# A change to a kernel

A Trainium2 kernel in Tile. Each change is traced through the code before it is run; then its result is given, and at the end why.

## The inputs

From the reference program:

~~~python
D_MODEL = 1024
BATCH = 1
SEQ = 1024
DEPTH = 2
GRID_W = 64
CTX_LEN = 256
D_FF = 4 * D_MODEL
NORM_EPS = 1e-6
ROPE_THETA = 10000.0
Q_BLOCK = 128
N_MOD = 6
MLA_HEADS = 8
MLA_Q_RANK = 256
MLA_KV_RANK = 128
MLA_NOPE = 64
MLA_ROPE = 32
MLA_V = 64
ML_HEADS = 4
ML_DK = 128
ML_DV = 128
ML_CONV = 3
ML_CHUNK = 128
ML_F_BIAS_LO = 3.0
ML_F_BIAS_HI = 6.0
GQA_HEADS = 8
GQA_KV_HEADS = 2
GQA_GROUP = GQA_HEADS // GQA_KV_HEADS
GQA_DH = 128
N_GATES = 4 * ML_HEADS
EVEN_WIDTHS = (MLA_Q_RANK, MLA_KV_RANK, MLA_ROPE, 2 * ML_HEADS * ML_DK, ML_HEADS * ML_DV, ML_HEADS * ML_DV, N_GATES)
EVEN_SPLITS = tuple(int(s) for s in np.cumsum(EVEN_WIDTHS)[:-1])
EVEN_IN = sum(EVEN_WIDTHS)
EVEN_MIX = MLA_HEADS * MLA_V + ML_HEADS * ML_DV
ODD_SPLITS = (GQA_HEADS * GQA_DH, (GQA_HEADS + GQA_KV_HEADS) * GQA_DH)
ODD_IN = (GQA_HEADS + 2 * GQA_KV_HEADS) * GQA_DH
ODD_MIX = GQA_HEADS * GQA_DH
kernel_name = 'hybrid_mla_mlstm_gqa_dit_block'
_first_inputs = setup_inputs
~~~

The reference program's inputs, by name, type and shape:

~~~text
x: float32 [1, 1024, 1024]
c: float32 [1, 1024]
ctx: float32 [1, 256, 1024]
c_ctx: float32 [1024]
l0_ada_w: float32 [1024, 6144]
l0_ada_b: float32 [6144]
l0_norm1: float32 [1024]
l0_w_in: float32 [1024, 2480]
l0_mla_q_norm: float32 [256]
l0_mla_w_uq: float32 [256, 768]
l0_mla_kv_norm: float32 [128]
l0_mla_w_ukv: float32 [128, 1024]
l0_ml_conv: float32 [3, 1024]
l0_ml_gate_b: float32 [16]
l0_ml_head_norm: float32 [512]
l0_w_out: float32 [1024, 1024]
l0_norm2: float32 [1024]
l0_w1: float32 [1024, 4096]
l0_w2: float32 [4096, 1024]
l1_ada_w: float32 [1024, 6144]
l1_ada_b: float32 [6144]
l1_norm1: float32 [1024]
l1_w_in: float32 [1024, 1536]
l1_q_norm: float32 [128]
l1_k_norm: float32 [128]
l1_w_out: float32 [1024, 1024]
l1_norm2: float32 [1024]
l1_w1: float32 [1024, 4096]
l1_w2: float32 [4096, 1024]
final_norm: float32 [1024]
~~~

## The kernel

This version passes the check below. Parts that the changes do not touch are left out, as marked.

~~~python
import math
from contextlib import ExitStack
import numpy as np
import concourse.bass as bass
import concourse.tile as tile
from concourse import mybir
from concourse._compat import with_exitstack
F32 = mybir.dt.float32
F32R = mybir.dt.float32r
AF = mybir.ActivationFunctionType
OP = mybir.AluOpType
AX = mybir.AxisListType
PSUM = bass.MemoryType.PSUM
DRAM = bass.MemoryType.DRAM
P = 128
# ... lines 16 to 19 left out
T = CTX + SEQ
NTT = T // P
# ... lines 22 to 39 left out
def body(ctx: ExitStack, tc: tile.TileContext, a, out, dbg=None, mark=lambda label: None):
    nc = tc.nc
    act, dve, pool, pe = nc.scalar, nc.vector, nc.gpsimd, nc.tensor
    def load(dst, src):
        nc.sync.dma_start(dst, src)
    def dump(name, ap):
        if dbg is not None and name in dbg:
            pool.dma_start(dbg[name], ap)
    consts = ctx.enter_context(tc.tile_pool(name="consts", bufs=1))
    dram = ctx.enter_context(tc.tile_pool(name="dram", bufs=1, space=DRAM))
    actp = ctx.enter_context(tc.tile_pool(name="actp", bufs=1, reuse_waits="tile"))
    ident = consts.tile([P, P], F32, name="ident")
    load(ident, a["ident"])
# ... lines 53 to 73 left out
        pe.matmul(ps, whi, xhi, start=start, stop=False)
        pe.matmul(ps, whi, xlo, start=False, stop=False)
        pe.matmul(ps, wlo, xhi, start=False, stop=stop)
    def split_w(raw, hi, lo, eng_hi=act, eng_lo=pool):
        if eng_hi is act:
            act.copy(hi, raw)
        else:
            eng_hi.tensor_copy(hi, raw)
        eng_lo.tensor_tensor(lo, raw, hi.bitcast(F32), op=OP.subtract)
    def adaln(*args, **kw):
        for _ in adaln_steps(*args, **kw):
            pass
    def adaln_small(L, g, psp, tmpp):
        w = a[f"l{L}_ada_w"]
        ps = psp.tile([P, 512], F32, name="ps_ada", tag="N", bufs=2)
        for k in range(KT):
            raw = [tmpp.tile([P, 512], F32, name="ada_raw", tag=t, bufs=n)
                   for t, n in (("sq", 2), ("sq", 2), ("acc", 1), ("rs", 1))]
            for j in range(4):
                load(raw[j], w[k * P:(k + 1) * P, g * 2048 + j * 512:g * 2048 + (j + 1) * 512])
            yield
            for j in range(4):
                pe.matmul(ps[32 * j:32 * j + 32, :], cs[:, k, :], raw[j], start=(k == 0), stop=(k == KT - 1))
        adaln_end(L, g, ps, psp.tile([P, 4, P], F32, name="pt_ada", tag="N", bufs=2), tmpp, "sq")
        yield
    def adaln_steps(L, g, rawp, psp, tmpp, ptag, araw=None, stag="ada_sb"):
        w = a[f"l{L}_ada_w"]
# ... lines 101 to 108 stand in the diff
                              start=(k == 0), stop=(k == KT - 1))
            yield
        adaln_end(L, g, ps, psp.tile([P, 4, P], F32, name="pt_ada", tag=ptag), tmpp, stag)
    def adaln_first(rawp, psp):
        w = a["l0_ada_w"].rearrange("p (w e c) -> p w e c", w=6, e=2)
        raws = {}
        def fetch(e, k):
            raws[e, k] = rawp.tile([P, 2, 512], F32, name="ada_raw", tag="ada_raw")
            load(raws[e, k], w[k * P:(k + 1) * P, 0:2, e, :])
        def mm(e, k, ps):
            for j in range(4):
                pe.matmul(ps[32 * j:32 * j + 32, :], cs[:, k, :], raws[e, k][:, j // 2, (j % 2) * 256:(j % 2) * 256 + 256],
                          start=(k == 0), stop=(k == KT - 1))
        def end(e, ps):
            sb = rawp.tile([P, 1024], F32, name="ada_sb", tag="ada_raw")[:, 0:256]
            act.copy(sb, ps)
            pt = psp.tile([P, 2, P], F32, name="pt_ada", tag="ada")
            for i in range(2):
                pe.transpose(pt[:, i, :], sb[:, i * P:(i + 1) * P], ident)
            ptv = pt.rearrange("p i (w q c) -> p w q i c", w=2, q=2)
# ... lines 129 to 132 left out
            for r in (1, 0):
# ... lines 134 to 137 left out
                dve.scalar_tensor_tensor(t[:, r, o:o + 4], m[:, 8 + o:12 + o], 1.0, V("l0_norm1")[:, o:o + 4],
                                         op0=OP.add, op1=OP.mult)
        return fetch, mm, end
    def adaln_end(L, g, ps, pt, tmpp, stag):
        sb = (tmpp.tile([P, 1024], F32, name="ada_sb", tag=stag)[:, 0:512] if stag == "ada_raw"
              else tmpp.tile([P, 512], F32, name="ada_sb", tag=stag, bufs=2))
        act.copy(sb, ps)
        for i in range(4):
            pe.transpose(pt[:, i, :], sb[:, i * P:(i + 1) * P], ident)
        ptv = pt.rearrange("p i (j c) -> p j i c", j=4)
# ... lines 148 to 152 left out
    def coef(L, which):
        gname, ci = (f"l{L}_norm1", 1) if which == 1 else (f"l{L}_norm2", 4)
        t = consts.tile([P, 2, 8], F32, name=f"coef{L}{which}")
        for r in range(2):
            dve.scalar_tensor_tensor(t[:, r, :], mods[L][:, r, ci * 8:ci * 8 + 8], 1.0, V(gname),
                                     op0=OP.add, op1=OP.mult)
# ... lines 159 to 168 left out
    class Slots:
        def __init__(self):
            self.n = {"w_hi": 0, "w_lo": 0}
        def tile(self, shape, dt, name, tag):
            u = self.n[tag] % 2
            self.n[tag] += 1
            return actp.tile(shape, dt, name=name, tag=f"act_{tag[2:]}{u}0")
    def split_half(src, hi, lo, rawp, eng_lo=pool):
        raw = rawp.tile([P, 512], F32, name="raw", tag="raw")
        n = 1
        for d in src.shape[1:]:
            n *= d
        r = raw[:, :n]
        if len(src.shape) == 3:
            r = r.rearrange("p (k c) -> p k c", k=src.shape[1])
        load(r, src)
        split_w(r, hi, lo, eng_lo=eng_lo)
    def load_wmov(src, c0, n, wp, rawp, pairs=(0, 1, 2, 3), got=None):
        sv = src.rearrange("(k p) c -> p k c", p=P)
        his, los = got if got is not None else ([], [])
        for j in pairs:
            hi = wp.tile([P, 2, 512], F32R, name="w_hi", tag="w_hi")
            lo = wp.tile([P, 2, 512], F32R, name="w_lo", tag="w_lo")
            for i in range(2):
                split_half(sv[:, 2 * j + i, c0:c0 + n], hi[:, i, :n], lo[:, i, :n], rawp, eng_lo=pool if i else dve)
            his.append(hi)
            los.append(lo)
        return his, los
    def load_w256(src, c0, wp, rawp):
        sv = src.rearrange("(k p) c -> p k c", p=P)
        his, los = [], []
        for j in range(2):
            hi = wp.tile([P, 4, 256], F32R, name="w_hi", tag="w_hi")
            lo = wp.tile([P, 4, 256], F32R, name="w_lo", tag="w_lo")
            for i in range(2):
                ks = slice(2 * i, 2 * i + 2)
                split_half(sv[:, 4 * j + 2 * i:4 * j + 2 * i + 2, c0:c0 + 256], hi[:, ks, :], lo[:, ks, :], rawp,
                           eng_lo=pool if i else dve)
            his.append(hi)
            los.append(lo)
        return his, los
    def load_wsta(src, wp, rawp, eng_lo=None):
        hi = wp.tile([P, KT, P], F32R, name="w_hi", tag="w_hi")
        lo = wp.tile([P, KT, P], F32R, name="w_lo", tag="w_lo")
        for i in range(2):
            ks = slice(4 * i, 4 * i + 4)
            split_half(src[:, ks, :], hi[:, ks, :], lo[:, ks, :], rawp, eng_lo=eng_lo or (pool if i else dve))
        return hi, lo
    def rsqrt(y, v, w):
        act.activation(y, v, AF.Ln)
        act.activation(y, y, AF.Exp, scale=-0.5)
        dve.tensor_tensor(w, y, y, op=OP.mult)
        dve.scalar_tensor_tensor(w, v, -0.5, w, op0=OP.mult, op1=OP.mult)
        dve.scalar_tensor_tensor(y, w, 1.5, y, op0=OP.add, op1=OP.mult)
    def rstd_small(y, ss, n, pool_):
        v = pool_.tile(list(ss.shape), F32, name="rsv")
        w = pool_.tile(list(ss.shape), F32, name="rsw")
        dve.tensor_scalar(v, ss, 1.0 / n, EPS, op0=OP.mult, op1=OP.add)
        rsqrt(y, v, w)
    def rstd_block(xk, n, psp, tmpp, ptag="N", adder=dve):
# ... lines 229 to 237 left out
        ps = psp.tile([P, 512], F32, name="ps_sum", tag=ptag)
# ... lines 239 to 242 left out
        act.activation(v[:, :n], ps[:, :n], AF.Identity, bias=epsc, scale=1.0 / D)
        rsqrt(rs[:, :n], v[:, :n], w[:, :n])
        return rs
    class Norm:
# ... lines 247 to 249 left out
        def sq(self, k):
# ... lines 251 to 253 left out
            if self.adder is pe:
                self.squares(1)
                self.sqs.append((k, sq))
# ... lines 257 to 264 left out
        def squares(self, most):
            while self.sqs and most:
                k, sq = self.sqs.pop(0)
# ... lines 268 to 271 left out
        def total(self):
            n, tmpp = self.n, self.tmpp
            if self.adder is pe:
# ... lines 275 to 282 left out
            act.activation(v[:, :n], ps[:, :n], AF.Identity, bias=epsc, scale=1.0 / D)
            rsqrt(self.rs[:, :n], v[:, :n], w[:, :n])
        def out(self, k, t0, cA, cB, A, lo_eng=dve):
# ... lines 286 to 288 left out
            dve.scalar_tensor_tensor(u[:, :n], self.xk(k), cA[:, k:k + 1], self.rs[:, :n], op0=OP.mult, op1=OP.mult)
            act.activation(hi, u[:, :n], AF.Identity, bias=cB[:, k:k + 1])
            if lo_eng is dve:
                dve.scalar_tensor_tensor(lo, u[:, :n], cB[:, k:k + 1], hi.bitcast(F32), op0=OP.add, op1=OP.subtract)
            else:
                act.activation(u[:, :n], u[:, :n], AF.Identity, bias=cB[:, k:k + 1])
                pool.tensor_tensor(lo, u[:, :n], hi.bitcast(F32), op=OP.subtract)
    class Queue:
        def __init__(self):
            self.q = []
        def put(self, *fns):
            self.q.extend(fns)
        def step(self, n=1):
            for _ in range(min(n, len(self.q))):
                self.q.pop(0)()
        def drain(self):
            self.step(len(self.q))
    class Act:
        def __init__(self, what, halves=(0, 1), blks=(0, 1, 2)):
            self.h = {}
            for u in halves:
                for b in blks:
                    for part in ("hi", "lo"):
                        self.h[part, u, b] = actp.tile([P, 4, BLK_ALL[b][1]], F32R, name=f"{what}_{part}{u}{b}",
                                                       tag=f"act_{part}{u}{b}")
        def at(self, part, k, t0, n):
            b = blk_of(t0)
            o = t0 - BLK_ALL[b][0]
            t = self.h[part, k // 4, b]
            assert o + n <= BLK_ALL[b][1]
            return t[:, k % 4, o:o + n]
        def hi(self, k, t0, n):
            return self.at("hi", k, t0, n)
        def lo(self, k, t0, n):
            return self.at("lo", k, t0, n)
        def half(self, part, u, t0, n):
            b = blk_of(t0)
            o = t0 - BLK_ALL[b][0]
            return self.h[part, u, b][:, :, o:o + n]
    def dump_act(name, A):
        if dbg is not None and name in dbg:
# ... lines 330 to 339 left out
    H1 = Act("hA")
    mid = ExitStack()
    lv = mid.enter_context(tc.tile_pool(name="lv", bufs=1, side="right", reuse_waits="tile"))
# ... lines 343 to 346 left out
    misc = lv.tile([P, NTT, 416], F32, name="misc")
# ... lines 348 to 352 left out
    psp = sm.enter_context(tc.tile_pool(name="psP", bufs=3, space=PSUM, reuse_waits="tile"))
    def p_misc(tts):
        for tt in tts:
            ps = psp.tile([P, 512], F32, name="ps_m", tag="A")
            token_proj(H1, tt, w_misc, ps[:, :432])
            act.copy(misc[:, tt, :], ps[:, :416])
            act.copy(gat[:, tt, :], ps[:, 416:432])
    with ExitStack() as s:
        rawp = s.enter_context(tc.tile_pool(name="ada_rawp", bufs=8, reuse_waits="tile"))
# ... lines 362 to 379 left out
        fetch, mm, end = adaln_first(rawp, nps)
# ... lines 381 to 386 left out
        ps = [nps.tile([P, 256], F32, name="ps_ada", tag="ada") for e in range(2)]
# ... lines 388 to 392 left out
        nm.append(x_norm(1))
# ... lines 394 to 406 left out
        nm.append(x_norm(2))
        mark("p_misc")
        for i in range(4):
            p_misc((2 * i,))
            if i < 3:
                nm[i + 2].total()
                if i < 2:
                    nm.append(x_norm(i + 3))
# ... lines 415 to 419 left out
    with ExitStack() as s:
        s.enter_context(sm)
        tmpp = s.enter_context(tc.tile_pool(name="w0tmp", bufs=2, reuse_waits="tile"))
# ... lines 423 to 437 left out
        for c0 in range(0, NTT, 4):
# ... lines 439 to 441 left out
            for i in range(n):
                pe.transpose(pf[:, i, :], gpad[:, c0 + i, :], ident)
                pe.transpose(pb[:, i, :], gpad[:, SIG[c0 + i], :], jmat)
            sl = slice(c0 * P, (c0 + n) * P)
            pfv = pf.rearrange("p i t -> p (i t)")[:, :n * P]
            pbv = pb.rearrange("p i t -> p (i t)")[:, :n * P]
            act.copy(GI[0:4, sl], pfv[0:4])
            dve.tensor_copy(GF[0:4, sl], pfv[64:68])
            act.copy(GI[32:36, sl], pbv[32:36])
# ... lines 451 to 459 left out
        dve.scalar_tensor_tensor(t1, GF, -1.0, GF, op0=OP.mult, op1=OP.min)
# ... lines 461 to 465 left out
        dve.scalar_tensor_tensor(GF, GF, 0.0, t1, op0=OP.min, op1=OP.subtract)
# ... lines 467 to 470 left out
        dve.tensor_tensor_scan(b, reset, GF, 0.0, op0=OP.mult, op1=OP.add)
# ... lines 472 to 476 left out
        dve.tensor_tensor(QA[0:64, :], gi, b, op=OP.subtract)
        dve.tensor_tensor(b, b, mx[:, 1:T + 1], op=OP.subtract)
        act.copy(QA[64:128, :], b)
        act.activation(QB[0:64, :], mx[:, 1:T + 1], AF.Exp, scale=-1.0)
        mprev = ch(mx[:, 0:T])[:, :, 0:1]
        nMe = ch(b)[:, :, P - 1:P]
        dve.tensor_tensor(ch(t1), ch(b), mprev.to_broadcast([64, NTT, P]), op=OP.add)
        act.activation(QB[64:128, :], t1, AF.Exp, bias=lnsc[0:64])
        dve.tensor_tensor(ch(GF), ch(QA[0:64, :]), nMe.to_broadcast([64, NTT, P]), op=OP.add)
# ... lines 486 to 490 left out
        selv = ident[0:64, 0:64].rearrange("p (a b) -> p a b", b=32)[:, :, 0:4]
        for c in range(NTT):
            dve.tensor_scalar(d2[:, c], selv, d1[:, c, :], None, op0=OP.mult)
# ... lines 494 to 499 left out
        for c in range(NTT):
            pq = gps.tile([P, 3, P], F32, name="pq", tag="pf")
            for i, q in enumerate((QA, QB, GI)):
                pe.transpose(pq[:, i, :], q[:, c * P:(c + 1) * P], ident)
            for d in range(2):
                src = pq.rearrange("p i (u w) -> p i u w", u=2)[:, :, :, 32 * d:32 * d + 4]
                dst = (col[:, 0, c] if d == 0 else colb[:, c]).rearrange("p (i u) h -> p i u h", u=2)
                dve.tensor_copy(dst, src)
# ... lines 508 to 510 left out
        for d in range(2):
# ... lines 512 to 514 left out
            pe.transpose(pr[0:80, :], cr, ident)
            rw = gp.tile([P, P], F32, name="rows", bufs=2)
            act.copy(rw[0:80, :], pr[0:80, :])
# ... lines 518 to 521 left out
        for tt in range(NTT):
            for i, (c0, n) in enumerate(((0, 256), (256, 128))):
                sq = lp.tile([P, 256], F32, name="msq", bufs=2)
                act.activation(sq[:, :n], misc[:, tt, c0:c0 + n], AF.Square, accum_out=lst[:, tt, i:i + 1])
        for i, n in enumerate((256, 128)):
            rstd_small(lrs[:, :, i], lst[:, :, i], n, lp)
        for tt in range(NTT):
            for i, (c0, n) in enumerate(((0, 256), (256, 128))):
                mv = misc[:, tt, c0:c0 + n]
                dve.tensor_scalar(mv, mv, lrs[:, tt, i:i + 1], None, op0=OP.mult)
        ckt = lp.tile([P, 2, NTT, 16], F32, name="ckt", bufs=1)
        load(ckt, a["tab_kpe"])
        x0, x1 = misc[:, :, 384:400], misc[:, :, 400:416]
        kt_ = [lp.tile([P, NTT, 16], F32, name=f"kpt{i}", bufs=1) for i in range(4)]
        for i, (xx, c) in enumerate(((x0, 0), (x1, 1), (x1, 0), (x0, 1))):
            pool.tensor_tensor(kt_[i], xx, ckt[:, c], op=OP.mult)
        pool.tensor_tensor(x0, kt_[0], kt_[1], op=OP.subtract)
# ... lines 539 to 542 left out
        load(hn, a["l0_ml_head_norm"].rearrange("(o f) -> o f", o=1).to_broadcast([P, 512]))
        for tt in range(NTT):
# ... lines 545 to 548 left out
            dve.tensor_tensor(og, og, hn, op=OP.mult)
# ... lines 550 to 557 left out
    with ExitStack() as s:
        psp = s.enter_context(tc.tile_pool(name="psP2", bufs=3, space=PSUM, reuse_waits="tile"))
        tmpp = s.enter_context(tc.tile_pool(name="w0tmp2", bufs=1, reuse_waits="tile"))
        mark("p_qk")
        cvo = VEC["conv"][0]
        for ft in range(8):
            fhi, flo = load_wsta(a["w0_qk"][ft], w0p, w0raw)
            pre = tmpp.tile([P, T + 4], F32, name="pre", tag="pre", bufs=1)
            for c in (0, 257, 258, T + 3):
                pool.memset(pre[:, c:c + 1], 0.0)
            for (t0, n, r) in BLK_ALL:
# ... lines 569 to 573 left out
                act.copy(pre[:, o:o + n], ps[:, :n])
            for (t0, n, o) in ((0, 256, 1), (256, 1024, 259)):
                dst = qk[:, ft, t0:t0 + n]
                w = [vec[:, cvo + ft * 3 + j:cvo + ft * 3 + j + 1] for j in range(3)]
                dve.tensor_scalar(dst, pre[:, o:o + n], w[1], None, op0=OP.mult)
                dve.scalar_tensor_tensor(dst, pre[:, o - 1:o - 1 + n], w[0], dst, op0=OP.mult, op1=OP.add)
                dve.scalar_tensor_tensor(dst, pre[:, o + 1:o + 1 + n], w[2], dst, op0=OP.mult, op1=OP.add)
                last_silu = act.activation(dst, dst, AF.Silu)
        mark("p_v")
        table_after(last_silu)
        w = load_wmov(a["w0_v"], 0, 512, w0p, w0raw)
        for tt in range(NTT):
            ps = psp.tile([P, 512], F32, name="ps_v", tag="A")
            token_proj(H1, tt, w, ps)
            act.copy(vaug[:, tt, :, 0:128], ps.rearrange("p (h e) -> p h e", h=4))
    w0s.close()
    dump("misc", misc)
    dump("qk", qk)
    dump("vaug", vaug)
    mark("mlstm")
    mix = Act("mix", halves=(1,))
    with ExitStack() as s:
        mp = s.enter_context(tc.tile_pool(name="mlw", bufs=1, reuse_waits="tile"))
        masks = mp.tile([P, 2, P], F32, name="masks")
        load(masks, a["masks"])
# ... lines 599 to 605 stand in the diff
        C = [mp.tile([P, 4, 129], F32, name=f"C{d}") for d in range(2)]
        mps = s.enter_context(tc.tile_pool(name="mps", bufs=1, space=PSUM, reuse_waits="tile"))
        visited = set()
        def decays(c, d):
            cl = col[:, d, c]
            src = rows_d[d, c * 8:c * 8 + 8].rearrange("(o q h) t -> o q h t", o=1, q=2)
            bd = wk_.tile([P, 4, P], F32, name="bd", bufs=3)
            load(bd, src[:, 0].to_broadcast([P, 4, P]))
            bq = None
            if c > 0:
                bq = wk_.tile([P, 4, P], F32, name="bq", bufs=3)
                load(bq, src[:, 1].to_broadcast([P, 4, P]))
            Dm = wk_.tile([P, 4, P], F32, name="Dm", bufs=3)
            for h in range(4):
                dve.scalar_tensor_tensor(Dm[:, h, :], bd[:, h, :], cl[:, 0, h:h + 1], masks[:, d, :],
                                         op0=OP.add, op1=OP.min)
            act.activation(Dm, Dm, AF.Exp, bias=lnsc)
            return Dm, bq
        def intra(c, d, Dm, bq):
            n = c if d == 0 else SIG[c]
            tsl = slice(n * P, (n + 1) * P)
            cl = col[:, d, c]
            pS = mps.tile([P, 4, P], F32, name="pS", tag="S")
            for h in range(4):
                pe.matmul(pS[:, h, :], qk[:, 4 + h, tsl], qk[:, h, tsl], start=True, stop=True)
            St = wk_.tile([P, 4, P], F32, name="St")
            dve.tensor_tensor(St, pS, Dm, op=OP.mult)
            qs = wk = None
            if c > 0:
                qs = wk_.tile([P, 4, P], F32, name="qs")
                pool.tensor_tensor(qs, bq, qk[:, 0:4, tsl], op=OP.mult)
            if c < NTT - 1:
                pk = mps.tile([P, 4, P], F32, name="pk", tag="pk")
                for h in range(4):
                    pe.transpose(pk[:, h, :], qk[:, 4 + h, tsl], ident)
                wk = wk_.tile([P, 4, P], F32, name="wk")
                for h in range(4):
                    act.activation(wk[:, h, :], pk[:, h, :], AF.Copy, scale=cl[:, 4, h:h + 1])
            return St, qs, wk
        def mstep(c, d, St, qs, wk):
# ... lines 646 to 657 left out
            if c < NTT - 1:
                for u in range(2):
# ... lines 660 to 662 left out
                    ups.append(up)
            for u, up in enumerate(ups):
                for h in (2 * u, 2 * u + 1):
                    if c == 0:
                        dve.tensor_copy(C[d][:, h, :], up[:, h % 2, :])
                    else:
                        dve.scalar_tensor_tensor(C[d][:, h, :], C[d][:, h, :], dec[:, c, d, h:h + 1],
                                                 up[:, h % 2, :], op0=OP.mult, op1=OP.add)
# ... lines 671 to 674 left out
            for h in range(4):
                src = num[h // 2][:, h % 2, 0:128]
                if first:
                    act.activation(hb(n)[:, h, :], src, AF.Copy, scale=dn[:, h:h + 1])
                else:
                    dve.scalar_tensor_tensor(hb(n)[:, h, :], src, dn[:, h:h + 1], hb(n)[:, h, :],
                                             op0=OP.mult, op1=OP.add)
            return None if first else n
        def readout(n):
# ... lines 684 to 692 left out
            pool.tensor_tensor(y, y, rr.unsqueeze(2).to_broadcast([P, 4, P]), op=OP.mult)
            pool.tensor_tensor(y, y, og.rearrange("p (h e) -> p h e", h=4), op=OP.mult)
            return n, y
        def readout_t(n, y, psp, tag, bufs):
            py = psp.tile([P, 4, P], F32, name="py", tag=tag, bufs=bufs)
            for h in range(4):
                pe.transpose(py[:, h, :], y[:, h, :], ident)
            mh, ml = mix.half("hi", 1, n * P, P), mix.half("lo", 1, n * P, P)
            act.copy(mh, py)
            dve.tensor_tensor(ml, py, mh.bitcast(F32), op=OP.subtract)
        ada = (x for L, g in ((0, 1), (0, 2))
               for x in adaln_steps(L, g, None, mps, wk_, "ada", araw))
        steps = [(c, d) for c in range(NTT) for d in range(2)]
        dcy = [decays(*steps[0]), decays(*steps[1])]
        ahead, done, outs = intra(*steps[0], *dcy.pop(0)), [], []
        for i, (c, d) in enumerate(steps):
            cur = ahead
            if i + 1 < len(steps):
                ahead = intra(*steps[i + 1], *dcy.pop(0))
            if i + 2 < len(steps):
                dcy.append(decays(*steps[i + 2]))
            n = mstep(c, d, *cur)
            if done:
                outs.append(readout(done.pop()))
                while len(outs) > 2:
                    readout_t(*outs.pop(0), mps, "bc", 1)
            if n is not None:
                done.append(n)
            next(ada, None)
        outs.append(readout(done.pop()))
        assert next(ada, None) is None
        coef(0, 2)
    mlx.close()
    dump("mods", mods[0])
    dump("mods1", mods[1])
    def attn_pools(s):
        spp = s.enter_context(tc.tile_pool(name="attp", bufs=4, reuse_waits="tile"))
        sp = s.enter_context(tc.tile_pool(name="att", bufs=1, reuse_waits="tile"))
        ps = s.enter_context(tc.tile_pool(name="attps", bufs=1, space=PSUM, reuse_waits="tile"))
        return sp, spp, ps
    def rsums(sp, sm, rsum):
        if sm.shape[-1] > 1:
            tot = sp.tile([P, 2], F32, name="tot", bufs=2)
            dve.tensor_reduce(tot, sm, axis=AX.X, op=OP.add)
# ... lines 737 to 743 stand in the diff
        def plan(u, ta):
            nk = nk_of(u)
            ch = [(0, 256)] if nk == 256 else [(1024, 256), (0, 512), (512, 512)]
            m = len(ch)
            S = {}
            def open_():
                S["mx"] = sp.tile([P, 2, 3], F32, name="mxs", bufs=3)
                S["nm"] = sp.tile([P, 2], F32, name="nm", bufs=3)
                S["sm"] = sp.tile([P, 2, 3], F32, name="sm", bufs=3)
                S["q"] = q_of(u)
                S["k"] = k_of(u)
                sb = ps.tile([P, 2, 256], F32, name="sb", tag="S", bufs=7)
                for qi in range(2):
                    S[qi, 0] = sb[:, qi, :]
                    mm(qi, 0)
                if m == 1:
                    dve.tensor_reduce(S["nm"], sb, axis=AX.X, op=OP.max, negate=True)
                else:
                    dve.tensor_reduce(S["mx"][:, :, 0], sb, axis=AX.X, op=OP.max)
            def mm(qi, i):
                k0, n = ch[i]
                qh, ql = S["q"]
                kh, kl = S["k"]
                mm3(S[qi, i], qh[:, qi * P:(qi + 1) * P], ql[:, qi * P:(qi + 1) * P], kh[:, k0:k0 + n],
                    kl[:, k0:k0 + n], True, True)
            def piece(qi, i):
                S[qi, i] = ps.tile([P, 512], F32, name="st", tag="S", bufs=7)
                mm(qi, i)
                dve.tensor_reduce(S["mx"][:, qi, i:i + 1], S[qi, i], axis=AX.X, op=OP.max)
                if i == m - 1:
                    dve.tensor_reduce(S["nm"][:, qi:qi + 1], S["mx"][:, qi, 0:m], axis=AX.X, op=OP.max, negate=True)
            def ex(qi, i):
                if i == 0:
                    S["p", qi] = spp.tile([P, T], F32, name="pt")
                k0, n = ch[i]
                act.activation(S["p", qi][:, k0:k0 + n], S[qi, i], AF.Exp, bias=S["nm"][:, qi:qi + 1],
                               accum_out=S["sm"][:, qi, i:i + 1])
            nkt = nk // P
            ng = nkt // 2
            def tr(g):
                tp = ps.tile([P, 2, 256], F32, name="tp", tag="S", bufs=7)
                for kk in range(2):
                    for qi in range(2):
                        kt = 2 * g + kk
                        pe.transpose(tp[:, kk, qi * P:(qi + 1) * P], S["p", qi][:, kt * P:(kt + 1) * P], ident)
                hi = sp.tile([P, 2, 256], F32R, name="phi", bufs=2)
                lo = sp.tile([P, 2, 256], F32R, name="plo", bufs=2)
                act.copy(hi, tp)
                dve.tensor_tensor(lo, tp, hi.bitcast(F32), op=OP.subtract)
                S["g", g] = (hi, lo)
            def pv(g):
                if g == 0:
                    S["o"] = ps.tile([P, 256], F32, name="o", tag="O", bufs=1)
                hi, lo = S.pop(("g", g))
                for kk in range(2):
                    ops = v_of(u, 2 * g + kk)
# ... lines 800 to 810 stand in the diff
                end = ta + 1
                tb = ta + 3
            else:
                for j, (qi, i) in enumerate(((0, 1), (0, 2), (1, 1), (1, 2))):
                    put(ta + 1 + j, 1, lambda qi=qi, i=i: piece(qi, i))
                for qi in range(2):
                    for i in range(3):
                        put(ta + 3 + 2 * qi + i // 2, 3, lambda qi=qi, i=i: ex(qi, i))
# ... lines 819 to 824 stand in the diff
            tb = max(tb, tb_free)
            for g in range(ng):
                put(tb + g, 0, lambda tr=tr, g=g: tr(g))
                put(tb + g + 1, 2, lambda pv=pv, g=g: pv(g))
            put(tb + ng, 4, lambda u=u, S=S: post(u, S["o"], S["sm"][:, :, 0:(1 if nk_of(u) == 256 else 3)]))
            tb_free = tb + ng
            ta = max(end, tb_free - 7)
        for t in sorted(at):
            for _, _, fn in sorted(at[t], key=lambda x: (x[0], x[1])):
                fn()
    with ExitStack() as s:
        mp = s.enter_context(tc.tile_pool(name="mla", bufs=1, reuse_waits="tile"))
        lat = mp.tile([P, 3, 2, T], F32R, name="lat")
        kop = [mp.tile([P, 2, T], F32R, name=f"kop{i}") for i in range(2)]
        sp, spp, ps = attn_pools(s)
        wp = s.enter_context(tc.tile_pool(name="mlaw", bufs=1, reuse_waits="tile"))
        st_ = {}
        def q_weights(h):
            if h == 8:
                return
            wq = wp.tile([P, 2, P], F32, name="uq_raw")
            load(wq, a["w0_uq"][h])
            whi = wp.tile([P, 2, P], F32R, name="uq_hi")
            wlo = wp.tile([P, 2, P], F32R, name="uq_lo")
            split_w(wq, whi, wlo)
            st_["w", h] = (whi, wlo)
        units = [(h, t0) for h in range(8) for t0 in range(0, T, 256)]
        def tab_slice(i):
            if i < len(units):
                t0 = units[i][1]
                st_["tab", i] = wp.tile([P, 256], F32, name="tab")
                load(st_["tab", i], a["tab_mla"][units[i][0] % 2, :, t0:t0 + 256])
        wr = spp.tile([P, 2, 8, 64], F32, name="ukv_raw", tag="pt")
        load(wr, a["w0_ukv"])
        uhi = mp.tile([P, 2, 8, 64], F32R, name="ukv_hi")
        ulo = mp.tile([P, 2, 8, 64], F32R, name="ukv_lo")
        split_w(wr, uhi, ulo)
# ... lines 862 to 890 stand in the diff
        rsm = mp.tile([P, NTT, 8], F32, name="rsm")
        def fresh_keys(u):
            h = u[0]
            for (k0, n, r) in BLK_ALL:
                pk = ps.tile([P, 512], F32, name="pkn", tag="S", bufs=7)
                wh, wl = [w[:, 0, h:h + 2, :].rearrange("p h e -> p (h e)") for w in (uhi, ulo)]
                mm3(pk[:, :n], wh, wl, lat[:, 2, 0, k0:k0 + n], lat[:, 2, 1, k0:k0 + n], True, True)
                for i in range(2):
                    o = slice(64 * i, 64 * i + 64)
                    act.copy(kop[i][o, 0, k0:k0 + n], pk[o, :n])
                    dve.tensor_tensor(kop[i][o, 1, k0:k0 + n], pk[o, :n], kop[i][o, 0, k0:k0 + n].bitcast(F32),
                                      op=OP.subtract)
        def pre(u):
            h, t0 = u
            whi, wlo = st_["w", h]
            n = 256
            pq = ps.tile([P, n], F32, name="pq_", tag="S", bufs=7)
            for k in range(2):
                mm3(pq, whi[:, k, :], wlo[:, k, :], lat[:, k, 0, t0:t0 + n], lat[:, k, 1, t0:t0 + n], k == 0, k == 1)
            qf = sp.tile([P, n], F32, name="qf")
            dve.tensor_tensor(qf, pq, st_.pop(("tab", units.index(u))), op=OP.mult)
            tab_slice(units.index(u) + 1)
            if t0 == T - 256:
                q_weights(h + 1)
            qhi = sp.tile([P, n], F32R, name="qhi", bufs=2)
            qlo = sp.tile([P, n], F32R, name="qlo", bufs=2)
            act.copy(qhi, qf)
            pool.tensor_tensor(qlo, qf, qhi.bitcast(F32), op=OP.subtract)
            st_[u] = (qhi, qlo)
        def values(h):
            vt = mp.tile([P, NTT, 4, P], F32R, name="vt", tag="vt")
            st_["v"] = vt
            for tt in range(NTT):
                pv_ = ps.tile([P, 4, 64], F32, name="pv_", tag="S", bufs=7)
                tsl = slice(tt * P, (tt + 1) * P)
                pvf = pv_.rearrange("p h e -> p (h e)")
                vw = [w[:, 1, h:h + 4, :].rearrange("p h e -> p (h e)") for w in (uhi, ulo)]
                mm3(pvf, lat[:, 2, 0, tsl], lat[:, 2, 1, tsl], vw[0], vw[1], True, True)
                act.copy(vt[:, tt, :, 0:64], pv_)
                dve.tensor_tensor(vt[:, tt, :, 64:128], pv_, vt[:, tt, :, 0:64].bitcast(F32), op=OP.subtract)
        def v_of(u, kt):
# ... lines 932 to 934 left out
            vt = st_["v"]
            return [(vt[:, kt, h % 4, :], 0), (vt[:, kt, h % 4, :], 1)]
        def post(u, o, sm):
            h, t0 = u
            if h % 2 == 0 and t0 == 0:
                st_["o"] = mp.tile([P, T], F32, name="op_", tag="op_", bufs=1)
            op_ = st_["o"]
            rsums(sp, sm, rsm[:, t0 // P:t0 // P + 2, h])
            cs_ = slice(t0, t0 + 256)
            th = sp.tile([P, 256], F32, name="oth")
            mine, other = (slice(0, 64), slice(64, 128)) if h % 2 == 0 else (slice(64, 128), slice(0, 64))
            act.copy(th[mine], o[other])
            dve.tensor_tensor(op_[mine, cs_], o[mine], th[mine], op=OP.add)
            if h % 2 == 1:
                pr = ps.tile([P, 2, P], F32, name="pr", tag="S", bufs=7)
                for v in range(2):
                    ex = sp.tile([P, 2, 64], F32, name="ex", bufs=2)
                    dve.tensor_copy(ex, rsm[:, t0 // P + v, h - 1:h + 1].unsqueeze(2).to_broadcast([P, 2, 64]))
                    pe.transpose(pr[:, v, :], ex.rearrange("p a b -> p (a b)"), ident)
                of = sp.tile([P, 256], F32, name="of")
                dve.tensor_tensor(of, op_[:, cs_], pr.rearrange("p u t -> p (u t)"), op=OP.mult)
                hi, lo = mix.hi(h // 2, t0, 256), mix.lo(h // 2, t0, 256)
# ... lines 957 to 963 stand in the diff
        tp = s.enter_context(tc.tile_pool(name="ft", bufs=2, side=side, reuse_waits="tile"))
        wA = (Slots() if side == "right" else
              s.enter_context(tc.tile_pool(name="wA", bufs=2, side=side, reuse_waits="tile")))
        rawp = s.enter_context(tc.tile_pool(name="fraw", bufs=4, side=side, reuse_waits="tile"))
        return s, tp, wA, rawp
    def finish(L, M, x_src, blk_ids, wout, w1, w2, pools, before_last, tail, after, behind, aside=()):
        mark(f"wout{L}")
        tp, wA, rawp = pools
        cA, cB = coefA[(L, 2)], mods[L][:, :, 24:32]
        blks = [(b, *BLK_ALL[b]) for b in blk_ids]
        b, t0, n, r = blks[-1]
        cut = blks[:-1] + [(b, t0, n // 2, r), (b, t0 + n // 2, n // 2, r)]
        bg = Queue()
        with ExitStack() as s:
            psp = s.enter_context(tc.tile_pool(name="psF", bufs=3, space=PSUM, reuse_waits="tile"))
            ws = [load_wsta(wout[0], wA, rawp)]
            xp = s.enter_context(tc.tile_pool(name="xTp", bufs=1, side="right" if L else "left", reuse_waits="tile"))
# ... lines 981 to 985 left out
            H = Act.__new__(Act)
            H.h = {}
            def norm_tail(nm, b, t0, n, r):
                def total():
                    if t0 == BLK_ALL[b][0]:
                        H.h.update(Act(f"hF{L}", blks=(b,)).h)
                    nm.total()
                bg.put(total, *[lambda k=k: nm.out(k, t0, cA[:, r, :], cB[:, r, :], H) for k in range(KT)])
            with ExitStack() as s1:
                wp = s1.enter_context(tc.tile_pool(name="wop", bufs=6, reuse_waits="tile"))
                for ft in range(1, 8):
                    ws.append(load_wsta(wout[ft], wA if ft < 2 else wp, rawp))
                    if ft in (3, 5) and ft // 2 < len(blk_ids):
                        x_src(xb[blk_ids[ft // 2]], blk_ids[ft // 2])
                for b, t0, n, r in cut:
                    x = xk(b, t0, n)
                    nm = Norm(x, n, psp, tp, adder=dve)
                    for ft in range(8):
# ... lines 1004 to 1008 left out
                        dve.scalar_tensor_tensor(x(ft), p[:, :n], mods[L][:, r, 16 + ft:17 + ft], x(ft),
                                                 op0=OP.mult, op1=OP.add)
# ... lines 1011 to 1016 left out
            wp = hs2.enter_context(tc.tile_pool(name="fw2", bufs=2, reuse_waits="tile"))
            hp2 = hs.enter_context(tc.tile_pool(name="fh2", bufs=1, side="left" if L else "right", reuse_waits="tile"))
            F, wa = {}, {}
            def phA_load(f):
                wa[f] = load_wsta(w1[f], wA, rawp, eng_lo=pool)
                bhi = wp.tile([P, D], F32R, name="w2_hi")
                blo = wp.tile([P, D], F32R, name="w2_lo")
                for i in range(2):
                    cs_ = slice(512 * i, 512 * i + 512)
                    split_half(w2[f * P:(f + 1) * P, cs_], bhi[:, cs_], blo[:, cs_], rawp)
# ... lines 1027 to 1030 left out
            def phA_mm(f, blks):
                ahi, alo = wa[f]
                _, _, ghi, glo = F[f]
                for (b, t0, n, r) in blks:
# ... lines 1035 to 1042 left out
                    dve.tensor_tensor(glo[:, t0:t0 + n], t[:, :n], ghi[:, t0:t0 + n].bitcast(F32), op=OP.subtract)
# ... lines 1044 to 1046 left out
            def phB1(fs, d, b, t0, n, r):
                p = psp.tile([P, 512], F32, name="p_b", tag="B")
                for f in fs:
                    bhi, blo, ghi, glo = F[f]
                    dsl = slice(d * P, (d + 1) * P)
# ... lines 1052 to 1054 left out
                dve.scalar_tensor_tensor(x, p[:, :n], mods[L][:, r, 40 + d:41 + d], x, op0=OP.mult, op1=OP.add)
# ... lines 1056 to 1066 left out
            for g in range(NF // 2):
# ... lines 1068 to 1076 left out
                else:
                    assert next(extra, None) is None
# ... lines 1079 to 1094 left out
    H = Act.__new__(Act)
    H.h = {}
    fs_, tp, wA, rawp = open_finish("left")
    ls1 = ExitStack()
    nx = {}
    def before_l1():
        coef(1, 1)
        coef(1, 2)
        nx["w"] = load_w256(a["l1_w_in"], 1280, wA, rawp)
        nx["v32"] = ls1.enter_context(tc.tile_pool(name="gqav", bufs=1, side="right", reuse_waits="tile")).tile(
            [P, NTT, 256], F32, name="v32")
    def after_l0(bg, nm, b, t0, n, r, xt):
        def total():
            H.h.update(Act("hB", blks=(b,)).h)
# ... lines 1109 to 1111 left out
        bg.put(total, *[lambda k=k: nm.out(k, t0, coefA[(1, 1)][:, r, :], mods[1][:, r, 0:8], H,
                                              pool if k % 2 else dve) for k in range(KT)])
    def gains(tb):
        gr = tb.tile([P, 2, P], F32, name="gr")
        load(gr[:, 0, :], a["l1_q_norm"].rearrange("(o f) -> o f", o=1).to_broadcast([P, P]))
        load(gr[:, 1, :], a["l1_k_norm"].rearrange("(o f) -> o f", o=1).to_broadcast([P, P]))
# ... lines 1118 to 1122 left out
    def tables(i, tt, gr, tmp):
# ... lines 1124 to 1129 left out
        for j in range(2):
            pool.tensor_tensor(t[:, 0, :, j, :], g4[:, :, j, :], c3, op=OP.mult)
            pool.tensor_tensor(t[:, 1, :, j, :], g4[:, :, 1 - j, :], s3, op=OP.mult)
        return t
    def rope(src, nh, t, dst):
        u = tp.tile([P, 4, P], F32, name="ru", tag="nu", bufs=2)
        w = tp.tile([P, 4, P], F32, name="rw_", tag="sq", bufs=2)
        cb = t[:, 0].rearrange("p a j f -> p (a j f)").unsqueeze(1).to_broadcast([P, nh, P])
        dve.tensor_tensor(u[:, :nh, :], src, cb, op=OP.mult)
        s4 = src.rearrange("p h (a j f) -> p h a j f", a=2, j=2)
# ... lines 1140 to 1142 left out
        for j in range(2):
            sb = t[:, 1, :, j, :].unsqueeze(1).to_broadcast([P, nh, 2, 32])
            dve.tensor_tensor(w4[:, :, :, j, :], s4[:, :, :, 1 - j, :], sb, op=OP.mult)
            pool.tensor_tensor(d4[:, :, :, j, :], u4[:, :, :, j, :], w4[:, :, :, j, :],
                               op=OP.subtract if j == 0 else OP.add)
    def kv_l1(bg, psp, xp):
# ... lines 1149 to 1151 left out
        with ExitStack() as s:
# ... lines 1153 to 1156 left out
            def values(tt):
                p = psp.tile([P, 512], F32, name="p_v", tag="A")
                token_proj(H, tt, nx["w"], p[:, :256])
                act.copy(nx["v32"][:, tt, :], p[:, :256])
                bg.step(3)
            def keys(tt):
# ... lines 1163 to 1167 left out
                if tt < 2:
                    dve.tensor_tensor(ktok, k3, gr[:, 1, :].unsqueeze(1).to_broadcast([P, 2, P]), op=OP.mult)
# ... lines 1170 to 1173 left out
                for h in range(2):
                    dve.tensor_scalar(ktok[:, h, :], ktok[:, h, :], krs[:, h:h + 1], None, op0=OP.mult)
                turn.append((tt, ktok))
                if len(turn) > 1:
                    turned(*turn.pop(0))
                bg.step(2)
            def turned(tt, ktok):
                pk = psp.tile([P, 512], F32, name="p_kt", tag="B")[:, :256].rearrange("p (h e) -> p h e", h=2)
                for h in range(2):
                    pe.transpose(pk[:, h, :], ktok[:, h, :], ident)
                tsl = slice(tt * P, (tt + 1) * P)
                act.copy(kT[:, :, 0, tsl], pk)
                dve.tensor_tensor(kT[:, :, 1, tsl], pk, kT[:, :, 0, tsl].bitcast(F32), op=OP.subtract)
            turn = []
            for tt in range(6):
                values(tt)
                if tt == 2:
                    wk = xp.tile([P, 2, KT, 256], F32R, name="wk", tag="xT1")
                    for i in range(4):
                        ks = slice(2 * i, 2 * i + 2)
                        split_half(a["l1_w_in"].rearrange("(k p) c -> p k c", p=P)[:, ks, 1024:1280], wk[:, 0, ks, :],
                                   wk[:, 1, ks, :], rawp, eng_lo=pool if i % 2 else dve)
            for tt in range(NTT):
                keys(tt)
            for tt in range(6, NTT):
                values(tt)
                if turn:
                    turned(*turn.pop(0))
            bg.drain()
    def x_input(dst, b):
        t0, n, r = BLK_ALL[b]
        load(dst, xt_d[:, :, t0:t0 + n])
    finish(0, mix, x_input, (0, 1, 2), a["w0_out"], a["w0_1"], a["l0_w2"], (tp, wA, rawp), before_l1, False, after_l0,
           kv_l1, ((1, 0), (1, 1), (1, 2)))
    v32, kT = nx["v32"], nx["kT"]
    with ExitStack() as s:
        gp = s.enter_context(tc.tile_pool(name="gqaq", bufs=1, side="right", reuse_waits="tile"))
        qtok = gp.tile([P, 8, 8, P], F32, name="qtok")
        with ExitStack() as s1:
# ... lines 1213 to 1215 left out
            psp = s1.enter_context(tc.tile_pool(name="psG", bufs=8, space=PSUM, reuse_waits="tile"))
# ... lines 1217 to 1219 left out
            for g in range(2):
                w = load_wmov(a["l1_w_in"], g * 512, 512, wA, rawp, (0, 1))
                w = load_wmov(a["l1_w_in"], g * 512, 512, w1x, rawp, (2, 3), w)
                for tt in range(8):
# ... lines 1224 to 1230 left out
                    dve.tensor_scalar(qrs, qrs, float(128 ** -0.5), None, op0=OP.mult)
                    qd = qtok[:, tt, 4 * g:4 * g + 4, :]
                    rope(q3, 4, tables(0, tt, gr, tmp), qd)
                    pool.tensor_tensor(qd, qd, qrs.unsqueeze(2).to_broadcast([P, 4, P]), op=OP.mult)
# ... lines 1235 to 1238 left out
        mix = Act("mixB", blks=(1, 2))
        sp, spp, ps = attn_pools(s)
        gp = s.enter_context(tc.tile_pool(name="gqa2", bufs=1, reuse_waits="tile"))
        rsm = gp.tile([P, 8, 8], F32, name="rsm1")
        st_ = {}
        def pre(u):
            h, t0 = u
            if t0 == 0 and h % 4 == 0:
                kv = h // 4
                vv = gp.tile([P, 2, NTT, P], F32R, name="vv", tag="vv", bufs=2)
                src = v32[:, :, kv * P:(kv + 1) * P]
                act.copy(vv[:, 0], src)
                pool.tensor_tensor(vv[:, 1], src, vv[:, 0].bitcast(F32), op=OP.subtract)
                st_["v", kv] = vv
            pq = ps.tile([P, 2, P], F32, name="pqt", tag="S", bufs=7)
            for v in range(2):
                pe.transpose(pq[:, v, :], qtok[:, t0 // P + v, h, :], ident)
            qhi = sp.tile([P, 256], F32R, name="qhi", bufs=3)
            qlo = sp.tile([P, 256], F32R, name="qlo", bufs=3)
            pqf = pq.rearrange("p u t -> p (u t)")
            act.copy(qhi, pqf)
            dve.tensor_tensor(qlo, pqf, qhi.bitcast(F32), op=OP.subtract)
            st_[u] = (qhi, qlo)
        def v_of(u, kt):
            vv = st_["v", u[0] // 4]
            return [(vv[:, 0, kt, :], 0), (vv[:, 0, kt, :], 1), (vv[:, 1, kt, :], 0)]
        def post(u, o, sm):
            h, t0 = u
            rsums(sp, sm, rsm[:, t0 // P:t0 // P + 2, h])
            pr = ps.tile([P, 2, P], F32, name="pr", tag="S", bufs=7)
            for v in range(2):
                pe.transpose(pr[:, v, :], rsm[:, t0 // P + v, h:h + 1].to_broadcast([P, P]), ident)
            rb = sp.tile([P, 256], F32, name="rb", bufs=1)
            act.copy(rb, pr.rearrange("p u t -> p (u t)"))
            of = sp.tile([P, 256], F32, name="of", bufs=2)
            dve.tensor_tensor(of, o, rb, op=OP.mult)
            hi, lo = mix.hi(h, CTX + t0, 256), mix.lo(h, CTX + t0, 256)
            act.copy(hi, of)
            pool.tensor_tensor(lo, of, hi.bitcast(F32), op=OP.subtract)
        attention(sp, spp, ps, [(h, t0) for h in range(8) for t0 in range(0, SEQ, 256)], lambda u: T, pre,
                  lambda u: st_.pop(u), lambda u: (kT[:, u[0] // 4, 0], kT[:, u[0] // 4, 1]), v_of, post)
    dump_act("mix1", mix)
    ls1.close()
    fs_, tp, wA, rawp = open_finish("right")
    def x_spilled(dst, b):
        t0, n, r = BLK_ALL[b]
# ... lines 1285 to 1309 left out
def _constants():
# ... lines 1311 to 1319 left out
    scale = f((64 + 32) ** -0.5)
# ... lines 1321 to 1384 left out
~~~

## The check

Each version is built for the chip and then run in the instruction-level simulator with its race detector on. The run must end, and the outputs must be finite and agree with the reference within bounds. A version can fail by a data race, a semaphore race, a deadlock, NaN or inf, wrong values, a read of memory that it has not written, or a refusal by the build. The simulator fills memory that was never written with NaN and refuses most reads of bytes that still belong to an earlier tile. Tile gives a tile its slot at its first write; tiles of one tag take their slots in the order in which the code first writes them, while other ready work may be reordered; a deadlock over slots is found when the kernel is built.

## Change 1, to the kernel above

~~~diff
--- before.py
+++ after.py
@@ -101,8 +101,11 @@
         ps = psp.tile([P, 512], F32, name="ps_ada", tag=ptag)
         for k in range(KT):
             for i in range(2):
-                raw = (rawp.tile([P, 1024], F32, name="ada_raw", tag="ada_raw") if rawp is not None
-                       else araw[k % 2][:, i * 1024:(i + 1) * 1024])
+                if rawp is not None:
+                    raw = rawp.tile([P, 1024], F32, name="ada_raw", tag="ada_raw")
+                else:
+                    raw = araw[0]
+                    araw.append(araw.pop(0))
                 load(raw, w[k * P:(k + 1) * P, g * 2048 + i * 1024:g * 2048 + (i + 1) * 1024])
                 for j in (2 * i, 2 * i + 1):
                     pe.matmul(ps[32 * j:32 * j + 32, :], cs[:, k, :], raw[:, (j % 2) * 512:(j % 2) * 512 + 512],
@@ -599,7 +602,10 @@
         wk_ = s.enter_context(tc.tile_pool(name="mwork", bufs=2, reuse_waits="tile"))
         hbt = [actp.tile([P, n // P, 4, P], F32, name=f"hb{b}", tag=f"act_hi0{b}")
                for b, (t0, n, r) in enumerate(BLK_ALL)]
-        araw = [actp.tile([P, 2048], F32, name=f"araw{i}", tag=f"act_lo0{i + 1}") for i in range(2)]
+        araw = []
+        for i, n in ((0, 1), (1, 2), (2, 2)):
+            at_ = actp.tile([P, n, 1024], F32, name=f"araw{i}", tag=f"act_lo0{i}")
+            araw += [at_[:, j, :] for j in range(n)]
         def hb(n):
             b = blk_of(n * P)
             return hbt[b][:, n - BLK_ALL[b][0] // P]
@@ -737,7 +743,7 @@
         else:
             tot = sm[:, :, 0]
         dve.reciprocal(rsum, tot)
-    def attention(sp, spp, ps, units, nk_of, pre, q_of, k_of, v_of, post, fresh_keys=None):
+    def attention(sp, spp, ps, units, nk_of, pre, q_of, k_of, v_of, post, fresh_keys=None, late=()):
         at = {}
         def put(t, order, fn):
             at.setdefault(t, []).append((order, len(at.setdefault(t, [])), fn))
@@ -800,11 +806,11 @@
                     for idx, (v, w) in enumerate(ops):
                         pe.matmul(S["o"], v, (hi if w == 0 else lo)[:, kk, :], start=(g == 0 and kk == 0 and idx == 0),
                                   stop=(g == ng - 1 and kk == 1 and idx == len(ops) - 1))
-            late = fresh_keys is not None and u[1] == 0 and u[0] % 2 == 0
+            new_keys = fresh_keys is not None and u[1] == 0 and u[0] % 2 == 0
             put(ta - (3 if fresh_keys else 2), -1, lambda: pre(u))
-            if late:
+            if new_keys:
                 put(ta, 1.5, lambda: fresh_keys(u))
-            put(ta, 2.5 if late else 1, open_)
+            put(ta, 2.5 if new_keys else 1, open_)
             if m == 1:
                 for qi in range(2):
                     put(ta + 1, 3, lambda qi=qi: ex(qi, 0))
@@ -819,6 +825,8 @@
                 end = ta + 5
                 tb = ta + 7
             return S, end, tb, ng, tr, pv
+        for t, fn in late:
+            put(t, 4, fn)
         ta, tb_free = 3, 0
         for u in units:
             S, end, tb, ng, tr, pv = plan(u, ta)
@@ -862,29 +870,29 @@
         q_weights(0)
         tab_slice(0)
         gq, gkv = V("q_norm"), V("kv_norm")
-        for t0 in range(0, NTT, 2):
-            pl = ps.tile([P, 4, P], F32, name="pl", tag="S", bufs=7)
-            pl2 = ps.tile([P, 4, P], F32, name="pl2", tag="S", bufs=7)
-            for u in range(2):
-                tt = t0 + u
-                pe.transpose(pl[:, u, :], misc[:, tt, 0:128], ident)
-                pe.transpose(pl[:, 2 + u, :], misc[:, tt, 128:256], ident)
-                pe.transpose(pl2[:, u, :], misc[:, tt, 256:384], ident)
-                pe.transpose(pl2[0:96, 2 + u, :], misc[:, tt, 320:416], ident)
-            tsl = slice(t0 * P, (t0 + 2) * P)
-            for i, (src, g) in enumerate(((pl[:, 0:2, :], gq[:, 0:1]), (pl[:, 2:4, :], gq[:, 1:2]),
-                                          (pl2[:, 0:2, :], gkv[:, 0:1]))):
-                src = src.rearrange("p u t -> p (u t)")
-                act.activation(lat[:, i, 0, tsl], src, AF.Copy, scale=g)
-                dve.scalar_tensor_tensor(lat[:, i, 1, tsl], src, g, lat[:, i, 0, tsl].bitcast(F32),
-                                         op0=OP.mult, op1=OP.subtract)
-            src = pl2[64:96, 2:4, :].rearrange("p u t -> p (u t)")
-            for kp, o in ((kop[0], 64), (kop[0], 96), (kop[1], 0), (kop[1], 32)):
-                act.copy(kp[o:o + 32, 0, tsl], src)
-                dve.tensor_tensor(kp[o:o + 32, 1, tsl], src, kop[0][64:96, 0, tsl].bitcast(F32), op=OP.subtract)
-        for n, y in outs:
-            readout_t(n, y, ps, "S", 7)
-        mix.h.update(Act("mix", halves=(0,)).h)
+        kx = spp.tile([P, NTT, 4, 32], F32, name="kx", tag="pt")
+        for t0, nt in ((0, 2), (2, 4), (6, 4)):
+            act.copy(kx[:, t0:t0 + nt], misc[:, t0:t0 + nt, 384:416].unsqueeze(2).to_broadcast([P, nt, 4, 32]))
+            tsl = slice(t0 * P, (t0 + nt) * P)
+            for i, g in ((0, gq[:, 0:1]), (1, gq[:, 1:2]), (2, gkv[:, 0:1]), (3, None)):
+                pl = ps.tile([P, 4, P], F32, name="pl", tag="S", bufs=7)
+                for u in range(nt):
+                    src = (misc[:, t0 + u, i * P:(i + 1) * P] if i < 3 else
+                           kx[:, t0 + u].rearrange("p r f -> p (r f)"))
+                    pe.transpose(pl[:, u, :], src, ident)
+                src = pl[:, 0:nt, :].rearrange("p u t -> p (u t)")
+                if i < 3:
+                    act.activation(lat[:, i, 0, tsl], src, AF.Copy, scale=g)
+                    dve.scalar_tensor_tensor(lat[:, i, 1, tsl], src, g, lat[:, i, 0, tsl].bitcast(F32),
+                                             op0=OP.mult, op1=OP.subtract)
+                else:
+                    for kp, o in ((kop[0], slice(64, 128)), (kop[1], slice(0, 64))):
+                        act.copy(kp[o, 0, tsl], src[o])
+                        dve.tensor_tensor(kp[o, 1, tsl], src[o], kp[o, 0, tsl].bitcast(F32), op=OP.subtract)
+        def mix_ready():
+            mix.h.update(Act("mix", halves=(0,)).h)
+        late = [(10 + 4 * i, lambda n=n, y=y: readout_t(n, y, ps, "S", 7)) for i, (n, y) in enumerate(outs)]
+        late.append((10 + 4 * len(outs), mix_ready))
         mark("mla")
         mid.close()
         mp = s.enter_context(tc.tile_pool(name="mla2", bufs=1, reuse_waits="tile"))
@@ -957,7 +965,7 @@
                 act.copy(hi, of)
                 pool.tensor_tensor(lo, of, hi.bitcast(F32), op=OP.subtract)
         attention(sp, spp, ps, units, lambda u: 256 if u[1] == 0 else T,
-                  pre, lambda u: st_.pop(u), lambda u: (kop[u[0] % 2][:, 0], kop[u[0] % 2][:, 1]), v_of, post, fresh_keys)
+                  pre, lambda u: st_.pop(u), lambda u: (kop[u[0] % 2][:, 0], kop[u[0] % 2][:, 1]), v_of, post, fresh_keys, late)
     dump_act("mix", mix)
     def open_finish(side):
         s = ExitStack()
~~~

### Trace

1. The hunks in order.
 - `adaln_steps`: the staging buffer becomes `araw[0]`, followed by `araw.append(araw.pop(0))`.
 - mlstm setup: `araw` becomes five 1024-wide views of three `actp` tiles, tags `act_lo00`, `act_lo01` and `act_lo02`.
 - `attention` signature: gains `late=()`.
 - `plan`: the local `late` is renamed `new_keys`.
 - `attention` body: `put(t, 4, fn)` runs for each late pair.
 - MLA prologue: four transposes go into each `pl` bank, a new tile `kx` in tag `pt` holds the rope key four times over, and the `kop` writes cover 64 partitions. The last `readout_t` calls and the half-0 `mix` tiles move into the schedule, past `mid.close()`.
 - `attention` call: passes `late`.

2. Do the views fit? With CTX 256 and SEQ 1024, the blocks are (0,256), (256,512) and (768,512), as `hb` and `Act` use them. `Act` gives `act_lo00` 4·256 = 1024 words, and `act_lo01` and `act_lo02` 4·512 = 2048 words each. The new tiles `[P, n, 1024]` with n = 1, 2, 2 are 1024, 2048 and 2048 words. No tag grows. `at_[:, j, :]` is `[P, 1024]`, the shape of the source slice `i * 1024:(i + 1) * 1024`.

3. Rotation by hand.
 - k=0,i=0 takes view 0 and k=0,i=1 takes view 1. k=1 takes 2 and 3, and k=2 takes 4 and 0. At k=7,i=1, the sixteenth load, the index is 15 mod 5 = 0.
 - The second load of view 0 overwrites bytes that the k=0,i=0 matmuls read. Both accesses go through the same Tile tile, so the tracked write-after-read supplies the wait.
 - The name `raw` is bound before the rotation, so the matmuls read the view just loaded.
 - Generator (0,2) continues with the same list, which still holds five entries. With `rawp` given, `araw` would never be touched.

4. Is `act_lo00` still live elsewhere? H1 held it, and its last printed reader is `token_proj(H1, tt, w, ps)` under `p_v`, before `w0s.close()`. `hbt` uses the `act_hi0*` tags and `mix` holds only half 1. The slot is free, after the wait for the H1 readers. The next owner is `Act("mix", halves=(0,))`, made after all of `ada` has been traced.

5. The rename: is there a leftover use of `late` in `plan`? The conditions are `if new_keys:` and `2.5 if new_keys else 1`. The remaining `late` is the parameter, looped over once before the units. The GQA call omits it and gets `()`. `put` and `at` are defined at the top of `attention`, before that loop.

6. `kx` is `[P, 10, 4, 32]` = 1280 words, equal to `[P, T]`, so tag `pt` does not grow. Its copies cover tiles 0..1, 2..5 and 6..9, each `[P, nt, 4, 32]` from `misc[..., 384:416]` broadcast on the third dim. Each copy comes just before the transposes that read it, so no unwritten word is read. The pool has four slots: `wr` takes one, `kx` the next, and both have readers that depend on no later `pt` tile. An SBUF-to-SBUF copy with a partition dim and three free dims is a legal ScalarE form.

7. Transposes and ranges.
 - Trip (0,2): `pl[:, 0]` and `pl[:, 1]` are written and `src = pl[:, 0:2, :]` is read, so the unwritten half is not touched. Trip (2,4) gives tsl 256:768 with 512 columns, exactly one 2 KiB bank. Trip (6,4) gives 768:1280. Together they cover T.
 - i = 0, 1, 2 read misc columns 0:128, 128:256 and 256:384, matching the q latent (256) and kv latent (128), with gains `gq[:,0]`, `gq[:,1]` and `gkv[:,0]`, as before.
 - In one bank, each transpose's `first_mm` clears bits and not data. The Trainium skill's PSUM page says packed transposes are fine because nothing accumulates.

8. i = 3: output partition 32r+f holds rope feature f. The old code put the same 32 rows at `kop[0]` 64 and 96, and at `kop[1]` 0 and 32. The new code puts rows 64:128 of `src` into `kop[0]` and rows 0:64 into `kop[1]`, so every 32-row block is the same vector. The low part now subtracts `kp[o, 0, tsl]`, the rounding of the same value. Input and output share start partition 64 or 0. DVE has one PSUM input and one SBUF input, so the two-PSUM-input rule is met. `fresh_keys` writes the complementary rows 0:64 and 64:128, so all 128 rows of each operand are written.

9. Does `mix_ready` come before any half-0 use?
 - `outs` can hold 2 after the loop's trimming and gains one at the end, so 3 at most. `late` then falls at 10, 14, 18, with `mix_ready` at 22.
 - Unit (0,0): ta 3, tb 6, post 7, next ta 4. Unit (0,256): tb 11, post 16, next ta 9. The next three post at 21, 26 and 31. Unit (1,0): ta 24, tb 31, post 32.
 - Even heads do not reach `mix.hi`. The first lookup `mix.hi(0, 0, 256)` is at 32, after 22. `readout_t` uses half 1, which already exists.

10. Could the extra `S` tiles deadlock? The tag has seven slots. A unit with ta=9 opens `sb` at 9 and adds pieces at 10..13. `ex` frees them from 12 through 15. At 14, before its `ex`, `sb`, (1,1) and (1,2) are live along with the next unit's `sb` and a passing `tp`: five. At 10 and 18 the count is no larger. `py` is read by ACT and DVE directly after its four transposes, and its inputs `y` depend on nothing in attention. A slot is therefore always reachable through earlier code.

11. Closures: `ps` in the lambda resolves when it is called. That is inside this `attention` call, while body's `ps` is still the pool from `attn_pools`; `n` and `y` are bound as defaults.

12. Does `y` survive `mid.close()`? Formerly its readers were traced before that close; now they come after it, with `mla2` opened in between. The line that sets `y` is left out. The printed code shows that `y` is read after both the mlstm `with` and `mlx.close()`, so it is likely in neither the work pool nor the mlstm one. The half-0 `mix` tiles, which retake `act_hi0*`, are still created, and so first written, only after the last `readout_t`; that order of writes could matter if `y` is `hb(n)` in `actp`. No printed line puts `y` in `lv`. This stays open, with no fault shown. `misc` is last read by the prologue transposes and `kx`, before `mid.close()`.

13. Ordering of the retaken slots: half-0 tiles are first written at the post of time 32. They wait for the transposes that read `hbt` and for the ada matmuls that read `araw`. Both are traced earlier, so no cycle forms.

14. Weighing: shapes, indices, slots and timing all close. The riskiest new access is the late read of `y` after `mid.close()`. The order that `late` keeps, `readout_t` at 10, 14, 18 and `mix_ready` at 22, closes it against reuse in `actp`; only its unseen pool leaves doubt. The forecast is that the version passes.

Verdict before the run: it passes the check (chance of passing: 84 in 100).

### Result

The version passed the check. It also gave the right result on a Trainium2 chip.

## Why change 1 passed

A near version deadlocked:

~~~text
DeadlockException: Deadlock detected!
Tile araw1_2659 (needed by I-2813, InstDMACopy from kernel.py::44) is waiting for a slot of tag 'act_lo01' of pool 'actp' (bufs=1); all of that tag's slots are held by araw1_2658.
Tile araw2_2661 (needed by I-2877, InstDMACopy from kernel.py::44) is waiting for a slot of tag 'act_lo02' of pool 'actp' (bufs=1); all of that tag's slots are held by araw2_2660.
If the tiles on a line above must be live at the same time, raise bufs= for their tag or give some of them another tag.
  line 1387, in kernel: with tile.TileContext(nc) as tc:
~~~

From that version to this one:

~~~diff
--- before.py
+++ after.py
@@ -603,6 +603,8 @@
         hbt = [actp.tile([P, n // P, 4, P], F32, name=f"hb{b}", tag=f"act_hi0{b}")
                for b, (t0, n, r) in enumerate(BLK_ALL)]
-        araw = [actp.tile([P, n, 1024], F32, name=f"araw{i}", tag=f"act_lo0{i}")[:, j, :]
-                for i, n in ((0, 1), (1, 2), (2, 2)) for j in range(n)]
+        araw = []
+        for i, n in ((0, 1), (1, 2), (2, 2)):
+            at_ = actp.tile([P, n, 1024], F32, name=f"araw{i}", tag=f"act_lo0{i}")
+            araw += [at_[:, j, :] for j in range(n)]
         def hb(n):
             b = blk_of(n * P)
~~~

`for i, n in ((0, 1), (1, 2), (2, 2)):` calls `actp.tile` once per tag, and `araw += [at_[:, j, :] for j in range(n)]` only slices the result. The five staging views therefore belong to three tiles, one for each single-slot tag `act_lo00`, `act_lo01` and `act_lo02`. Reloading a view is an ordinary tracked overwrite inside a live tile.

The near version put the `actp.tile` call inside the comprehension over `j`, so it ran five times and made two full-size tiles for each of `act_lo01` and `act_lo02`. By the rotation in `araw.append(araw.pop(0))`, load m uses view m mod 5. View 1 is loaded at k=0,i=1 and again at k=3,i=0, while view 2 is first loaded between them, at k=1,i=0. View 2's tile needs the slot of view 1's tile, which cannot be released before its later accesses, and those likely wait behind view 2's load and matmuls. The message names exactly this: `araw1_2659` waits for `act_lo01` held by `araw1_2658`. `araw2_2661` against `araw2_2660` is the same case for views 4 and 3. No pair is reported for `act_lo00`, which had one tile in both versions.

The deciding rule comes from the message and the stated slot rule: two `tile()` calls are two tiles, and in one tag with `bufs=1` they cannot be live together.

The trace in hindsight. The steps that decided it are 1 and 3. Step 1 counts "five 1024-wide views of three `actp` tiles", and step 3 closes reuse with "Both accesses go through the same Tile tile". They never name the slot deadlock that a tile per view would cause, so the central risk is closed without being stated. Steps 9 and 10, recounted, hold: late work at 10, 14, 18 and 22, first `mix.hi` at 32, and at most five `S` tiles of seven. One phrase is false: step 1's "four transposes go into each `pl` bank" holds for the trips (2,4) and (6,4), while the trip (0,2) puts in two, as step 7 has it; nothing rests on it. Step 12 rested on the left-out line that sets `y`; the pass shows its late read is sound in the simulator. Step 6 called the broadcast ScalarE copy legal without citing a rule; the build accepted it and the chip result was right.

To carry over. When staging buffers in a `bufs=1` tag are split into rotating views, count the `tile()` calls per tag as well as the bytes: slices of one tile can alternate, but two tiles whose uses interleave deadlock at build when the older tile's later uses wait behind the newer tile's load or matmuls.
